# A change to a kernel

A Trainium2 kernel in raw Bass. Each change is traced through the code before it is run; then its result is given, and at the end why.

## The inputs

From the reference program:

~~~python
D_MODEL = 1024
BATCH = 1
SEQ = 512
DEPTH = 2
CONF_WIDTH = 512
CONF_KERNEL = 31
SC_WIDTH = 512
SC_KERNEL = 3
MLA_HEADS = 8
QK_NOPE = 64
QK_ROPE = 32
V_HEAD = 64
Q_LORA = 384
KV_LORA = 256
MLA_WIDTH = MLA_HEADS * V_HEAD
ROPE_THETA = 10000.0
Q_BLOCK = 128
N_BRANCH = 3
LN_EPS = 1e-5
RMS_EPS = 1e-6
DEEPNORM_ALPHA = (2 * DEPTH) ** 0.25
DEEPNORM_BETA = (8 * DEPTH) ** -0.25
ADA_SCALE = 0.5
IN_SIZES = (2 * CONF_WIDTH, CONF_WIDTH, 3 * SC_WIDTH, SC_WIDTH, Q_LORA, KV_LORA, QK_ROPE, MLA_WIDTH, N_BRANCH * D_MODEL)
D_IN = 2 * CONF_WIDTH + CONF_WIDTH + 3 * SC_WIDTH + SC_WIDTH + Q_LORA + KV_LORA + QK_ROPE + MLA_WIDTH + N_BRANCH * D_MODEL
CTX_LEN = 256
GRID_W = 64
N_MIXERS = 2
EXPAND = 2
D_INNER = EXPAND * D_MODEL
MLSTM_HEADS = 4
MLSTM_HEAD_DIM = D_INNER // MLSTM_HEADS
CHUNK = 64
CONV_K = 3
FOURIER_GROUPS = 8
FOURIER_GROUP_DIM = D_INNER // FOURIER_GROUPS
N_MLSTM_LAYERS = (DEPTH + 1) // 2
N_FOURIER_LAYERS = DEPTH // 2
EPS = 1e-6
H = MLSTM_HEADS
def setup_inputs(seed=0):
    out = dict(first_inputs(seed))
    for name, value in second_inputs(seed + 1).items():
        if name != "x":
            out[name + "_2"] = value
    return out
def setup_inputs(seed=0):
    import zlib
    import numpy as np
    out = dict(_drawn_inputs(seed))
    spreads = {}
    factors = {'b_ada': 8.0,
     'conv_a_w': 2.808,
     'conv_a_b': 8.0,
     'ln_a_g': 8.0,
     'ln_a_b': 8.0,
     'q_norm_g': 8.0,
     'kv_norm_g': 8.0,
     'w_uq': 8.0,
     'w_ukv': 4.372,
     'w_c_out': 4.558,
     'm_conv_b_2': 3.446,
     'm_b_i_2': 8.0}
    for name, (base, spread) in spreads.items():
        noise = np.random.default_rng([zlib.crc32(name.encode()), seed]).standard_normal(out[name].shape)
        drawn = base * np.exp(spread * noise) if base else spread * noise
        out[name] = __import__('jax').numpy.asarray(drawn.astype(out[name].dtype))
    for name, factor in factors.items():
        out[name] = (out[name] * factor).astype(out[name].dtype)
    return out
~~~

## The kernel

This version passes the check below. Parts that the changes do not touch are left out, as marked.

~~~python
from contextlib import ExitStack
import numpy as np
import concourse.bass as bass
from concourse import mybir
F32 = mybir.dt.float32
F32R = mybir.dt.float32r
I32 = mybir.dt.int32
ACT = mybir.ActivationFunctionType
ALU = mybir.AluOpType
AX = mybir.AxisListType.X
D = 1024
KT = D // 128
S = 512
L1 = 2
WA = 512
NA = WA // 128
TAPS_A, TAPS_B = 31, 3
HEADS, NOPE, ROPE, VH = 8, 64, 32, 64
QL, KVL = 384, 256
ALPHA = (2 * L1) ** 0.25
LN_EPS, RMS_EPS = 1e-5, 1e-6
THETA = 10000.0
SM_SCALE = (NOPE + ROPE) ** -0.5
CTX = 256
SEQ = CTX + S
GW = 64
GR = S // GW
E2 = 2 * D
MH = 4
DH = E2 // MH
NC = DH // 128
FG = 8
FD = E2 // FG
HP = S // 2 + 2
EPS = 1e-6
# ... lines 36 to 42 stand in the diff
PER_LAYER = 87
PER_HEAD_A, PER_HEAD_B = 9, 12
BASE_A = L1 * PER_LAYER
BASE_B = BASE_A + MH * PER_HEAD_A
BASE_F = BASE_B + MH * PER_HEAD_B
NBLOCKS = BASE_F + 32 + 16
CONV_RATE = 5
TWO_PI_PARTS = [6.28125, float(np.float32(2 * np.pi - 6.28125) // 2.0**-21 * 2.0**-21)]
TWO_PI_PARTS.append(2 * np.pi - sum(TWO_PI_PARTS))
VEC = {}
_at = 0
for _l in range(L1):
    for _n, _w in (("conv_a_w", NA * TAPS_A), ("conv_a_b", NA), ("ln_a_g", NA), ("ln_a_b", NA),
                   ("conv_b_w", NA * TAPS_B), ("q_norm_g", QL // 128), ("kv_norm_g", KVL // 128),
                   ("ln_g", KT), ("ln_b", KT)):
        VEC[_n, _l] = _at
        _at += _w
for _l in range(4):
    VEC["b_ada", _l] = _at
    _at += 3 * KT
for _n, _w in (("norm_g", 2 * KT), ("m_conv_w", 16 * 9), ("m_conv_b", 16), ("m_ln_w", 16),
               ("m_skip", 16), ("norm_f", KT), ("m_b_i", 1), ("m_b_f", 1), ("rope", 4), ("not_first", 1)):
    VEC[_n, 0] = _at
    _at += _w
NVEC = _at
class Count:
    def __init__(self, known):
        self.n, self.at, self.known = 0, {}, known
    def mark(self, *label):
        self.n += 1
        if label:
            assert label not in self.at, label
            self.at[label] = self.n
        return 1
    def also(self, *label):
        assert label not in self.at, label
        self.at[label] = self.n
    def when(self, *label):
        return self.known[label] if self.known is not None else 1
def program(nc, io, known):
    ctx = ExitStack()
    with ctx:
        base = (nc.sbuf_base + 63) // 64 * 64
        names = [0]
        def at(offset, shape, dtype=F32):
            names[0] += 1
            return nc.alloc_sbuf_tensor_at(f"t{names[0]}_{offset}", list(shape), dtype, offset=base + offset)
        def sem(name):
            return ctx.enter_context(nc.semaphore(name))
        KB = 1024
        R_H, R_U, R_W = 0, 16 * KB, 48 * KB
        R_ADA, R_L, R_B = 84 * KB, 92 * KB, 122 * KB
        R_T, R_Q, R_V, R_C = 138 * KB, 148 * KB, 180 * KB, 196 * KB
        T = 2 * KB
        x = at(R_H, [128, KT, S])
        uH, uL = at(R_U, [128, KT, S], F32R), at(R_U + 16 * KB, [128, KT, S], F32R)
        w_raw = [at(R_W + 4 * KB * i, [128, BLK]) for i in range(RING)]
        w_hi = [at(R_W + 4 * KB * (RING + i), [128, BLK], F32R) for i in range(RING)]
        w_lo = [at(R_W + 4 * KB * (2 * RING + i), [128, BLK], F32R) for i in range(RING)]
        ada_raw = [at(R_ADA + T * i, [128, S]) for i in range(2)]
        ada_row = at(136 * KB, [128, S])
        ada_first = [at(o * KB, [128, 2, S]) for o in (*range(92, 133, 4), *range(148, 164, 4), 92, *range(164, 196, 4))]
        q_lat, kv_lat = at(R_L, [128, 3, S]), at(R_L + 3 * T, [128, 2, S])
        qnH, qnL = at(R_L + 5 * T, [128, 3, S], F32R), at(R_L + 8 * T, [128, 3, S], F32R)
# ... lines 107 to 116 left out
        qf, kf = at(R_Q, [96, HEADS, S]), at(R_Q + 16 * KB, [96, HEADS, S])
# ... lines 118 to 142 left out
        banks = [ctx.enter_context(nc.psum_tensor(f"bank{i}", [128, 512], F32)) for i in range(8)]
        x_park = nc.dram_tensor("x_park", [KT, 128, S], F32, kind="Internal").ap()
        pe_done, act_done, dve_done = sem("pe_done"), sem("act_done"), sem("dve_done")
        weights_hi, weights_lo = sem("weights_hi"), sem("weights_lo")
# ... lines 147 to 240 left out
        P, A, Dn = cp.when, ca.when, cd.when
# ... lines 242 to 244 left out
        def B_QL(l): return PER_LAYER * l
# ... lines 246 to 361 left out
        def _(act):
            split = [0]
            def split_to(n):
                while split[0] < min(n, NBLOCKS):
                    b = split[0]
                    act.wait_ge(raw_landed[b % RING], 16 * (b // RING + 1))
                    if b >= RING:
                        act.wait_ge(pe_done, P("block", b - RING))
                    if b in UKV_BLOCKS:
                        act.activation(w_hi[b % RING][:].rearrange("p (t h c) -> p t h c", t=2, h=HEADS),
                                       by_head(w_raw[b % RING]).rearrange("p h t c -> p t h c"), ACT.Copy).then_inc(weights_hi, 1)
                    else:
                        act.activation(w_hi[b % RING][:], w_raw[b % RING][:], ACT.Copy).then_inc(weights_hi, 1)
                    split[0] += 1
            def first_ada(k):
                act.dma_start(ada_first[k][:], io["w_ada"][2 * k:2 * k + 2].rearrange("t p c -> p t c")).then_inc(ada_first_landed[k], 16)
            for k in (0, 2, 8, 10):
                first_ada(k)
                if k == 0:
                    act.dma_start(tmp[2][:].bitcast(I32), io["positions"].partition_broadcast(128)).then_inc(pos_landed, 16)
                    act.wait_ge(c_landed, 16)
                    act.activation(c_t[:], c_in[:], ACT.Tanh, scale=0.5).then_inc(act_done, a("c_tanh"))
            def row_out(half):
                act.wait_ge(pe_done, P("ada_row", half))
                if half:
                    act.wait_ge(pe_done, P("ada_columns", half - 1))
                act.activation(ada_row[0:1, :], banks[6][0:1, :], ACT.Copy).then_inc(act_done, a("ada_row", half))
            for j in range(KT // 2):
                act.dma_start(x[:, j, :], io["x"][j]).then_inc(x_landed[0], 16)
            split_to(3)
            row_out(0)
            def root_ahead():
                act.activation(spare[:], eps_rms[:], ACT.Sqrt).then_inc(act_done, a())
            def layer_out(l, j):
                act.wait_ge(dve_done, Dn(l, "x_norm", j))
                act.activation(x[:, j, :], x[:, j, :], ACT.Identity, bias=V("ln_b", l, j)).then_inc(act_done, a(l, "y", j))
            def u_high(l, j):
                act.wait_ge(dve_done, Dn(l, "u", j))
                if l and j == 0:
                    act.wait_ge(pe_done, P("block", B_Y(l - 1) + 35))
                if l:
                    act.activation(uH[:, j, :], tmp[U_TMP[j % 3]][:], ACT.Identity, bias=scale1[:, 1, j:j + 1]).then_inc(act_done, a(l, "uH", j))
                else:
                    act.activation(uH[:, j, :], tmp[U_TMP[j % 3]][:], ACT.Copy).then_inc(act_done, a(l, "uH", j))
            def norm_squares(tiles, js, cols, label, tmp=tmp, ready=None):
                for j in js:
                    if ready:
                        act.wait_ge(*ready(j))
                    n = 3 if tmp is sq_t else 2
                    if j >= n:
                        act.wait_ge(pe_done, P(*label, "sq", j - n))
                    act.activation(tmp[j % n][:, 0:cols], tiles[:, j, :], ACT.Square).then_inc(act_done, a(*label, "sq", j))
            def norm_std(cols, n, label, tmp=tmp, bank=3):
                act.wait_ge(pe_done, P(*label, "sq", n - 1))
                act.activation(tmp[2][:, 0:cols], banks[bank][:, 0:cols], ACT.Sqrt, bias=eps_rms[:], scale=1.0 / (128 * n))\
                    .then_inc(act_done, a(*label, "std"))
            def norm_high(hi, j, cols, shift, label, tmp=tmp):
                act.wait_ge(dve_done, Dn(*label, "scaled", j))
                act.activation(hi[:, j, :], tmp[3 + j % 2][:, 0:cols], ACT.Identity, bias=shift).then_inc(act_done, a(*label, "uH", j))
            def x_source(l, i): return io["x"][i] if l == 0 else x_park[i]
            for l in range(L1):
                for j in range(KT):
                    if l == 0 and j == KT // 2:
                        row_out(1)
                    u_high(l, j)
# ... lines 427 to 435 stand in the diff
                def evac(dst, bank, label, step, func=ACT.Copy, **kw):
                    act.wait_ge(pe_done, P(*label))
                    act.activation(dst, bank, func, **kw).then_inc(act_done, a(*label))
                    if step is not None:
                        split_to(step + 1 + RING)
                def square(dst, src, label, j, free):
                    if free is not None:
                        act.wait_ge(pe_done, P(*free))
# ... lines 444 to 457 stand in the diff
                for j in range(3):
                    act.wait_ge(dve_done, Dn(l, "qn", j))
                    act.activation(qnH[:, j, :], q_lat[:, j, :], ACT.Copy).then_inc(act_done, a(l, "qnH", j))
                act.wait_ge(pe_done, P(l, "k_rope"))
                split_to(B_KR(l) + 1 + RING)
                act.wait_ge(pe_done, P(l, "kv_sq", 1))
                act.activation(tmp[0][:], banks[2][:], ACT.Sqrt, bias=eps_rms[:], scale=1.0 / KVL).then_inc(act_done, a(l, "kv_std"))
                for h in range(HEADS):
                    evac(qf[0:NOPE, h, :], banks[Q_BANK[h % 4]][0:NOPE, :], (l, "q", h), None)
                    if h == 2:
                        for j in range(2):
                            act.wait_ge(dve_done, Dn(l, "kn", j))
                            act.activation(knH[:, j, :], kv_lat[:, j, :], ACT.Copy).then_inc(act_done, a(l, "knH", j))
                    if h in (2, 5, 7):
                        split_to(B_UQ(l) + RING + (h + 1) * 3 // 8)
                for h in range(HEADS):
                    act.wait_ge(pe_done, P(l, "k", h // 2))
                    act.activation(kf[0:NOPE, h, :], banks[KV_BANK[h // 2 % 2]][NOPE * (h % 2):NOPE * (h % 2 + 1), :], ACT.Copy)\
                        .then_inc(act_done, a(l, "k", h))
                for t in range(4):
                    evac(v_tok[:, t, :], banks[KV_BANK[t % 2]][:], (l, "v", t), None)
                split_to(B_UKV(l) + 2 + RING)
                unit, scored = [0], [0]
                def exp_unit():
                    u = scored[0]
                    if u == len(UNITS):
                        return
                    scored[0] += 1
                    i, h = UNITS[u]
                    n = (i + 1) * 128
                    act.wait_ge(dve_done, Dn(l, "nmax", u))
                    if u >= 2:
                        act.wait_ge(pe_done, P(l, "probs_t", u - 2))
                    act.activation(prob[:, u % 2, 0:n], banks[3 + u % 2][:, 0:n], ACT.Exp, bias=nb[:, u % 2:u % 2 + 1],
                                   scale=SM_SCALE, accum_out=rs[:, u % 4:u % 4 + 1]).then_inc(act_done, a(l, "exp", u))
                def probs_unit():
                    u = unit[0]
                    i, h = UNITS[u]
                    n = (i + 1) * 128
                    act.wait_ge(pe_done, P(l, "probs_t", u))
                    if u >= 2:
                        act.wait_ge(pe_done, P(l, "pv", u - 2))
                    act.activation(prob_t[:, u % 2, 0:n], banks[5][:, 0:n], ACT.Copy).then_inc(act_done, a(l, "probs_t", u))
                    unit[0] += 1
                def o_turn(i):
                    act.wait_ge(pe_done, P(l, "o_t", i))
                    if l:
                        act.wait_ge(x_parked, 16 * KT)
                    act.activation(o_t[:, :, i * 128:(i + 1) * 128], banks[5][:].rearrange("p (c q) -> p c q", c=NA),
                                   ACT.Copy).then_inc(act_done, a(l, "o_t", i))
                def units(step, middle):
                    n = units_of(step)
                    if step == 0:
                        middle()
                        exp_unit()
                        return
                    for k in range(max(n, 1)):
                        exp_unit()
                        if k == 0:
                            middle()
                        if n:
                            if unit[0] > 1 and unit[0] % HEADS == 1:
                                o_turn(unit[0] // HEADS - 1)
                            probs_unit()
                for j in range(NA):
                    def mid(j=j):
                        act.wait_ge(pe_done, P(l, "a2", j))
                        if j >= 2:
                            act.wait_ge(dve_done, Dn(l, "a", j - 2))
                        act.activation(tmp[j % 2][:], banks[0][:], ACT.Tanh, scale=0.5).then_inc(act_done, a(l, "a2", j))
                        split_to(B_A(l) + 2 * j + 1 + RING)
                    units(2 * j, mid)
                    def mid(j=j):
                        act.wait_ge(pe_done, P(l, "a1", j))
                        split_to(B_A(l) + 2 * j + 2 + RING)
                    units(2 * j + 1, mid)
                for j in range(NA):
                    for k, name in enumerate(("xb", "gc", "gb", "bg")):
                        def mid(j=j, k=k, name=name):
# ... lines 537 to 547 left out
                            split_to(B_B(l) + 4 * j + k + 1 + RING)
# ... lines 549 to 551 left out
                for j in range(NA):
                    def mid(j=j):
# ... lines 554 to 559 left out
                        split_to(B_AG(l) + j + 1 + RING)
                    units(24 + j, mid)
                for j in range(NA):
# ... lines 563 to 568 left out
                    split_to(B_CG(l) + j + 1 + RING)
# ... lines 570 to 575 left out
                def merge_gate(j, k):
# ... lines 577 to 584 left out
                    split_to(B_Y(l) + 9 * q + 3 * c + k + 1 + RING)
# ... lines 586 to 615 left out
                for q in range(4):
# ... lines 617 to 624 left out
                    for c in range(2):
                        for k in range(3):
                            act.wait_ge(pe_done, P(l, "yb", 2 * q + c, k))
                            split_to(B_Y(l) + 9 * q + 6 + (3 * c + k + 1) // 2 + RING)
# ... lines 629 to 631 left out
                for j in range(KT):
                    act.wait_ge(pe_done, P(l, "wo", j))
                    split_to(B_O(l) + j + 1 + RING)
# ... lines 635 to 666 left out
            for j in range(KT // 2):
                layer_out(L1 - 1, j)
            for j in range(KT):
                norm_high(uH, j, S, ada[:, 2, j:j + 1], ("n0",))
                if j + KT // 2 < KT:
                    layer_out(L1 - 1, j + KT // 2)
            def xm_out(h, c):
# ... lines 674 to 683 left out
                split_to(AB["x", h, c] + 1 + RING)
# ... lines 685 to 715 left out
            split_to(AB["gates", 0] + 1 + RING - 1)
# ... lines 717 to 735 left out
            for h in range(MH):
# ... lines 737 to 747 left out
                for e in range(NC):
# ... lines 749 to 755 left out
                    if e % 2:
                        split_to(AB["q", h, e // 2] + 1 + RING)
# ... lines 758 to 768 left out
                for e in range(NC):
# ... lines 770 to 773 left out
                    if e % 2:
                        split_to(AB["k", h, e // 2] + 1 + RING)
# ... lines 776 to 809 left out
            for h in range(MH):
# ... lines 811 to 830 left out
                def values(tiles):
                    for t in tiles:
# ... lines 833 to 836 left out
                def o_tanh(i):
# ... lines 838 to 840 left out
                    split_to(B_Z(h) + 2 * i + 1 + RING)
                def z_tanh(i):
                    act.wait_ge(pe_done, P("z", h, i))
                    act.activation(t2[1][:], banks[1][:], ACT.Tanh, scale=0.5).then_inc(act_done, a("z", h, i))
                    split_to(B_Z(h) + 2 * i + 2 + RING)
# ... lines 846 to 887 left out
                for j in range(KT):
# ... lines 889 to 893 left out
                    if j % 2:
                        split_to(B_W(h) + j // 2 + 1 + RING)
# ... lines 896 to 900 left out
            def fu_evac(g):
                for c in range(2):
# ... lines 903 to 906 left out
                    split_to(B_FU(g) + c + 1 + RING)
# ... lines 908 to 913 left out
            def fz_evac(g):
# ... lines 915 to 918 left out
                for c in range(2):
# ... lines 920 to 923 left out
                    split_to(B_FZ(g) + c + 1 + RING)
# ... lines 925 to 937 left out
            for j in range(KT):
                act.wait_ge(pe_done, P("f_out", j))
                split_to(B_FO + 2 * j + 2 + RING)
# ... lines 941 to 948 left out
        def _(dve):
# ... lines 950 to 969 left out
            def first_ada_part(part, tiles=KT):
# ... lines 971 to 973 left out
                for k in range(tiles):
# ... lines 975 to 1055 left out
            def norm_parts(tiles, hi, lo, js, cols, shift, label, tmp=tmp, ready=None):
# ... lines 1057 to 1060 left out
                for j in js:
# ... lines 1062 to 1065 left out
                    dve.scalar_tensor_tensor(tmp[3 + j % 2][:, 0:cols], tiles[:, j, :], scale1[:, 1, j:j + 1], tmp[2][:, 0:cols],
# ... lines 1067 to 1085 left out
            for l in range(L1):
                for j in range(KT + 2 if l == 0 else 0):
                    if j == KT // 2:
                        for i in (j - 2, j - 1):
                            wa(l, "uH", i)
                            low(uL[:, i, :], tmp[U_TMP[i % 3]][:], uH[:, i, :], l, "uL", i)
                        first_ada_part(1)
                        first_ada_part(3, KT // 2)
                        first_half(1)
                    if j < KT:
                        if j >= 3:
                            wd(l, "uL", j - 3)
                        dve.tensor_scalar(tmp[U_TMP[j % 3]][:], x[:, j, :], scale1[:, 0, j:j + 1], ada[:, l, j:j + 1],
                                          ALU.mult, ALU.add).then_inc(dve_done, d(l, "u", j))
                    if j >= 2 and (l or j - 2 not in (KT // 2 - 2, KT // 2 - 1)):
                        wa(l, "uH", j - 2)
                        low(uL[:, j - 2, :], tmp[U_TMP[(j - 2) % 3]][:], uH[:, j - 2, :], l, "uL", j - 2)
                if l == 0:
                    wd()
                    rope_angle()
                    dve.wait_ge(consts_landed, 32)
                    scaled_vectors()
                    wa("rope_sin")
                    dve.tensor_scalar(rope[64:128, :], rope[64:128, :], r_sign, None, ALU.mult).then_inc(dve_done, d("rope"))
                for j in range(KT + 1 if l else 0):
                    if j < KT:
                        if j >= 3:
                            wd(l, "uL", j - 3)
                        dve.scalar_tensor_tensor(tmp[U_TMP[j % 3]][:], x[:, j, :], scale1[:, 0, j:j + 1], tmp[2][:], ALU.mult, ALU.mult)\
                            .then_inc(dve_done, d(l, "u", j))
                    if j:
                        wa(l, "uH", j - 1)
                        dve.scalar_tensor_tensor(uL[:, j - 1, :], tmp[U_TMP[(j - 1) % 3]][:], scale1[:, 1, j - 1:j], uH[:, j - 1, :].bitcast(F32),
                                                 ALU.add, ALU.subtract).then_inc(dve_done, d(l, "uL", j - 1))
                for j in range(KT if l else 0):
                    x_norm(l - 1, j)
                products(B_QL(l) + 1)
                if l == 0:
                    wd()
                    first_ada_part(4)
                    products(B_QL(l) + 2)
                    first_ada_part(5)
                products(B_QL(l) + 3)
                wa(l, "q_std")
                dve.reciprocal(tmp[2][:], tmp[2][:]).then_inc(dve_done, d(l, "q_rstd"))
                wd()
                for j in range(3):
                    dve.scalar_tensor_tensor(q_lat[:, j, :], q_lat[:, j, :], V("q_norm_g", l, j), tmp[2][:],
                                             ALU.mult, ALU.mult).then_inc(dve_done, d(l, "qn", j))
                if l == 0:
                    dve.wait_ge(gate_taken, 2)
                    ada_out(0, 0, 2 * KT, KT)
                    gate_over_alpha(0)
                    cd.also("first_gate")
                for j in range(3):
                    wa(l, "qnH", j)
                    low(qnL[:, j, :], q_lat[:, j, :], qnH[:, j, :], l, "qnL", j)
                products(B_KR(l))
                def rotate(dst, bank, *label):
                    wd()
                    dve.tensor_tensor(tmp[3][64:96, :], bank[64:96, :], rope[64:96, :], ALU.mult).then_inc(dve_done, d())
                    dve.tensor_tensor(tmp[4][64:96, :], bank[96:128, :], rope[96:128, :], ALU.mult).then_inc(dve_done, d())
                    wd()
                    dve.tensor_tensor(dst, tmp[3][64:96, :], tmp[4][64:96, :], ALU.add).then_inc(dve_done, d(*label))
                wp(l, "k_rope")
                rotate(tmp[2][64:96, :], banks[1], l, "k_rope")
                products(B_UQ(l))
                for h in range(HEADS):
                    wp(l, "q", h)
                    rotate(qf[64:96, h, :], banks[Q_BANK[h % 4]], l, "q_pe", h)
                    if h == 1:
                        wa(l, "kv_std")
                        dve.reciprocal(tmp[0][:], tmp[0][:]).then_inc(dve_done, d())
                        wd()
                        for j in range(2):
                            dve.scalar_tensor_tensor(kv_lat[:, j, :], kv_lat[:, j, :], V("kv_norm_g", l, j), tmp[0][:],
                                                     ALU.mult, ALU.mult).then_inc(dve_done, d(l, "kn", j))
                    if h == 3:
                        for j in range(2):
                            wa(l, "knH", j)
                            low(knL[:, j, :], kv_lat[:, j, :], knH[:, j, :], l, "knL", j)
                    if h % 2:
                        products(B_UQ(l) + h // 2 + 1)
                for h in range(HEADS):
                    dve.tensor_copy(kf[64:96, h, :], tmp[2][64:96, :]).then_inc(dve_done, d(l, "k_pe", h))
                wp(l, "v", 3)
                wd()
                dve.memset(a_pad[:, :, 0:PA], 0.0).then_inc(dve_done, d(l, "a_zero"))
                products(B_UKV(l) + 2)
                unit, scored, conv = [0], [0], [0]
                conv_ready = [0]
                def max_unit():
                    u = scored[0]
                    if u == len(UNITS):
                        return
                    scored[0] += 1
                    i, h = UNITS[u]
                    s = banks[3 + u % 2]
                    wp(l, "s", u)
                    dve.tensor_tensor(s[:, i * 128:(i + 1) * 128], s[:, i * 128:(i + 1) * 128], mask[:], ALU.add).then_inc(dve_done, d())
                    wd()
                    dve.tensor_reduce(mx[:, u % 2:u % 2 + 1], s[:, 0:(i + 1) * 128], AX, ALU.max).then_inc(dve_done, d())
                    wd()
                    dve.tensor_scalar(nb[:, u % 2:u % 2 + 1], mx[:, u % 2:u % 2 + 1], -SM_SCALE, None, ALU.mult)\
                        .then_inc(dve_done, d(l, "nmax", u))
                def o_unit(u):
                    i, h = UNITS[u]
                    wp(l, "pv", u)
                    wa(l, "exp", u)
                    dve.reciprocal(ri[:, u % 2:u % 2 + 1], rs[:, u % 4:u % 4 + 1]).then_inc(dve_done, d(l, "rsum", u))
                    wd()
                    if i and h == 0:
                        wp(l, "o_t", i - 1)
                    dve.tensor_scalar(o_rows[:, h * VH:(h + 1) * VH],
                                      banks[6 if u % 2 else 2][:, 0:VH], ri[:, u % 2:u % 2 + 1], None, ALU.mult)\
                        .then_inc(dve_done, d(l, "o", u))
                def conv_a(n):
                    while n and conv[0] < conv_ready[0] * TAPS_A:
                        j, k = conv[0] // TAPS_A, conv[0] % TAPS_A
                        src = a_pad[:, j, k:k + S]
                        if k == 0:
                            wd()
                            dve.tensor_scalar(a_acc[:, j, :], src, V("conv_a_w", l, j * TAPS_A), V("conv_a_b", l, j),
                                              ALU.mult, ALU.add).then_inc(dve_done, d(l, "tap", j, 0))
                        else:
                            wd(l, "tap", j, k - 1)
                            dve.scalar_tensor_tensor(a_acc[:, j, :], src, V("conv_a_w", l, j * TAPS_A + k), a_acc[:, j, :],
                                                     ALU.mult, ALU.add).then_inc(dve_done, d(l, "tap", j, k))
                        conv[0] += 1
                        n -= 1
                def units(step, middle):
                    n = units_of(step)
                    if step == 0:
                        middle()
                        max_unit()
                        products(B_A(l) + 1)
                        return
# ... lines 1223 to 1341 left out
                for j in range(KT):
# ... lines 1343 to 1345 left out
                    held = x if j < KT // 2 else x_old
                    dve.scalar_tensor_tensor(x[:, j, :], banks[j % 2][:], ada[:, l, 2 * KT + j:2 * KT + j + 1], held[:, j, :], ALU.mult, ALU.add)\
# ... lines 1348 to 1531 left out
            for h in range(MH):
                def values(tiles):
                    for t in tiles:
# ... lines 1535 to 1665 left out
        def _(pe):
# ... lines 1667 to 1673 left out
            def chunk(out, tiles, label, ends=()):
                for n, (b, s, xh, xl) in enumerate(tiles):
                    if n == 0 or b != tiles[n - 1][0]:
                        pe.wait_ge(weights_lo, b + 1)
                    wh, wl = w_at(b, s)
                    mm = product(out, wh, wl, xh, xl, n == 0, n == len(tiles) - 1)
                    if b in ends and n + 1 < len(tiles) and tiles[n + 1][0] != b:
                        mm.then_inc(pe_done, p("block", b))
                mm.then_inc(pe_done, p(*label))
                if tiles[-1][0] in ends:
                    cp.also("block", tiles[-1][0])
                for b in ends:
                    pair_columns(b)
            def u_chunk(bank, b, label):
                chunk(bank[:], [(b, k, uH[:, k, :], uL[:, k, :]) for k in range(KT)], label, (b,))
# ... lines 1689 to 1717 left out
                        pe.wait_ge(dve_done, Dn("ada_out", 0) if l else Dn("first_gate"))
                    ada_columns(g % ADA_PARTS, ada_acc[g % 2], ada_taken)
            def sum_rows(bank, tile, n, j, label):
                pe.matmul(bank[:], ones[:], tile, start=(j == 0), stop=(j == n - 1)).then_inc(pe_done, p(*label))
            def context_tile(c):
                b = AB["x", 0, c]
                pe.wait_ge(dve_done, Dn("nc", "uL", KT - 1))
                pe.wait_ge(weights_lo, b + 1)
                for k in range(KT):
                    product(banks[2 + c][:, 0:CTX], *w_at(b, k), cH2[:, k, :], cL2[:, k, :], k == 0, k == KT - 1)
            def norm_sums(js, cols, label, tmp=tmp, bank=3):
                for j in js:
                    pe.wait_ge(act_done, A(*label, "sq", j))
                    tile = sq_t[j % 3] if tmp is sq_t else tmp[j % 2]
                    pe.matmul(banks[bank][:, 0:cols], ones[:], tile[:, 0:cols], start=(j == 0), stop=(j == KT - 1))\
                        .then_inc(pe_done, p(*label, "sq", j))
            def first_scale(half):
                part, k0 = 2 + half, half * KT // 2
                if half:
                    pe.wait_ge(act_done, A("ada_row", 0))
                for k in range(k0, KT):
                    if k % 2 == 0:
                        pe.wait_ge(ada_first_landed[4 * part + k // 2], 16)
                    mm = pe.matmul(banks[6][0:1, :], c_act[:, k, 0:1], ada_first[4 * part + k // 2][:, k % 2, :],
                                   start=(k == k0), stop=(k == KT - 1))
                mm.then_inc(pe_done, p("ada_row", half))
                pe.wait_ge(dve_done, Dn("ada_first", half))
                for j in range(4):
                    o = 4 * half + j
                    pe.matmul(banks[7][:, o:o + 1], ada_acc[half][0][:, 128 * j:128 * (j + 1)], ones[:, 0:1], start=True, stop=True)
                if half:
                    pe.wait_ge(dve_done, Dn("ada_first", part))
                pe.wait_ge(act_done, A("ada_row", half))
                for j in range(4):
                    o = 4 * part + j
                    if half:
                        pe.matmul(banks[7][:, o:o + 1], tmp[4][:, 128 * j:128 * (j + 1)], ones[:, 0:1], start=True, stop=False)
                    mm = pe.matmul(banks[7][:, o:o + 1], ada_row[0:1, 128 * j:128 * (j + 1)], ones[0:1, 0:1], start=not half, stop=True)
                mm.then_inc(pe_done, p("ada_columns", half))
            pe.wait_ge(dve_done, Dn("c_act"))
            first_scale(0)
            for l in range(L1):
                first = [banks[0], banks[1], banks[4]][:2 if l else 3]
                first_chunks(first, B_QL(l), [(l, "q_lat", j) for j in range(3)],
                             lambda k: Dn(l, "uL", k), middle=(lambda: first_scale(1)) if l == 0 else None)
                if l:
                    u_chunk(banks[4], B_QL(l) + 2, (l, "q_lat", 2))
                pe.wait_ge(act_done, A(l, "q_lat", 1))
                u_chunk(banks[1], B_KVL(l), (l, "kv_lat", 0))
                if l == 0:
                    gate_columns(4)
                for j in range(3):
                    pe.wait_ge(act_done, A(l, "q_lat_sq", j))
                    sum_rows(banks[2], tmp[j % 2][:], 3, j, (l, "q_sq", j))
                pe.wait_ge(act_done, A(l, "q_lat", 0))
                u_chunk(banks[0], B_KVL(l) + 1, (l, "kv_lat", 1))
                if l == 0:
                    gate_columns(5)
                pe.wait_ge(act_done, A(l, "kv_lat", 0))
                u_chunk(banks[1], B_KR(l), (l, "k_rope"))
                pe.wait_ge(act_done, A(l, "q_std"))
                for j in range(2):
                    pe.wait_ge(act_done, A(l, "kv_lat_sq", j))
                    sum_rows(banks[2], tmp[j % 2][:], 2, j, (l, "kv_sq", j))
                pe.wait_ge(dve_done, Dn(l, "qnL", 2))
                for h in range(HEADS):
# ... lines 1784 to 1792 stand in the diff
                pe.wait_ge(dve_done, Dn(l, "knL", 1))
                b = B_UKV(l)
                for n in range(HEADS // 2):
                    if n == 0:
                        pe.wait_ge(dve_done, Dn(l, "k_rope"))
                    if n >= 2:
                        pe.wait_ge(act_done, A(l, "k", 2 * n - 3))
                    chunk(banks[KV_BANK[n % 2]][:], [(b + k, n, knH[:, k, :], knL[:, k, :]) for k in range(2)], (l, "k", n))
                for t in range(4):
                    pe.wait_ge(act_done, A(l, "v", t - 2) if t >= 2 else A(l, "k", 5 + 2 * t))
                    for k in range(2):
                        vh, vl = (w[(b + k) % RING][:, HEADS * NOPE:] for w in (w_hi, w_lo))
                        xh, xl = knH[:, k, t * 128:(t + 1) * 128], knL[:, k, t * 128:(t + 1) * 128]
                        mm = product(banks[KV_BANK[t % 2]][:], xh, xl, vh, vl, k == 0, k == 1)
                    mm.then_inc(pe_done, p(l, "v", t))
                cp.also("block", b)
                cp.also("block", b + 1)
                unit, scored = [0], [0]
                def score_unit():
                    u = scored[0]
                    if u == len(UNITS):
                        return
                    scored[0] += 1
                    i, h = UNITS[u]
                    if u == 0:
                        pe.wait_ge(act_done, A(l, "v", 3))
                        pe.wait_ge(dve_done, Dn(l, "k_pe", HEADS - 1))
                    if u >= 2:
                        pe.wait_ge(act_done, A(l, "exp", u - 2))
                    pe.matmul(banks[3 + u % 2][:, 0:(i + 1) * 128], qf[:, h, i * 128:(i + 1) * 128],
                              kf[:, h, 0:(i + 1) * 128], start=True, stop=True).then_inc(pe_done, p(l, "s", u))
                def pv_unit(u):
                    i, h = UNITS[u]
                    pe.wait_ge(act_done, A(l, "probs_t", u))
                    if u >= 2:
                        pe.wait_ge(dve_done, Dn(l, "o", u - 2))
                    for t in range(i + 1):
                        mm = pe.matmul(banks[6 if u % 2 else 2][:, 0:VH], prob_t[:, u % 2, t * 128:(t + 1) * 128],
                                       v_tok[:, t, h * VH:(h + 1) * VH], start=(t == 0), stop=(t == i))
                    mm.then_inc(pe_done, p(l, "pv", u))
                def turn_unit(u):
                    i, h = UNITS[u]
                    if u:
                        pe.wait_ge(act_done, A(l, "probs_t", u - 1))
                    pe.wait_ge(act_done, A(l, "exp", u))
                    for t in range(i + 1):
                        mm = pe.transpose(banks[5][:, t * 128:(t + 1) * 128], prob[:, u % 2, t * 128:(t + 1) * 128], ident[:])
                    mm.then_inc(pe_done, p(l, "probs_t", u))
                def turn_outputs(i):
                    pe.wait_ge(dve_done, Dn(l, "o", 8 * i + 7))
                    pe.wait_ge(act_done, A(l, "probs_t", min(8 * i + 8, 31)))
                    for c in range(NA):
                        mm = pe.transpose(banks[5][:, c * 128:(c + 1) * 128], o_rows[:, c * 128:(c + 1) * 128], ident[:])
                    mm.then_inc(pe_done, p(l, "o_t", i))
                def units(step, middle):
                    n = units_of(step)
                    if step == 0:
                        middle()
                        score_unit()
                        return
                    for k in range(max(n, 1)):
                        score_unit()
                        if k == 0:
                            middle()
                        if n:
                            u = unit[0]
                            tile_done = u > 1 and u % HEADS == 1
# ... lines 1860 to 1867 left out
                for j in range(NA):
                    def mid(j=j):
                        if j:
                            pe.wait_ge(act_done, A(l, "a2", j - 1))
                        else:
                            pe.wait_ge(dve_done, Dn(l, "q_pe", 5))
# ... lines 1874 to 1929 left out
                for q in range(4):
# ... lines 1931 to 1934 left out
                    for c in range(2):
                        jj = 2 * q + c
                        for k in range(3):
# ... lines 1938 to 1948 left out
                            chunk(banks[2 + n % 5][:], [(b, 4 * half + i, xh[:, i, :], xl[:, i, :]) for i in range(NA)],
# ... lines 1950 to 1952 left out
                for j in range(2, KT):
                    pe.wait_ge(dve_done, Dn(l, "r", j - 2))
                    chunk(banks[j % 2][:], [(B_O(l) + j, k, mH[:, k, :], mL[:, k, :]) for k in range(KT)], (l, "wo", j), (B_O(l) + j,))
# ... lines 1956 to 1990 left out
            def xm(h, c):
                if h == 0:
                    free = [(act_done, A("xm", 0, 0))] if c == 3 else []
                elif h == 1 and c == 0:
                    free = [(act_done, A("xm", 0, 2))]
                elif c == 0:
                    free = [(act_done, A("xm", h - 1, 3))]
                elif c == 1 and h > 1:
                    free = [(dve_done, Dn("qcL", h - 1, 2))]
                elif c == 2 and h == 1:
# ... lines 2001 to 2036 left out
            for h in range(MH):
# ... lines 2038 to 2044 left out
                for k in range(NC):
                    pe.wait_ge(xc_low, NC * h + k + 1)
                    for e in range(3):
                        if k == 0:
# ... lines 2049 to 2051 left out
                            elif e == 1:
# ... lines 2053 to 2108 left out
            for h in range(MH):
                def values(tiles):
                    for t in tiles:
                        if t >= 4:
                            pe.wait_ge(dve_done, Dn("vL", h, t - 4))
                        elif t >= 2:
                            pe.wait_ge(act_done, A("g_row", h, 1))
                        elif h:
# ... lines 2117 to 2186 left out
                for j in range(4, KT):
                    pe.wait_ge(dve_done, Dn("x2", h, j - 4))
                    b = B_W(h) + j // 2
                    chunk(banks[W_BANK[j % 4]][:], [(b, 4 * (j % 2) + c, yH[:, c, :], yL[:, c, :]) for c in range(NC)], ("out", h, j),
# ... lines 2191 to 2231 left out
            for j in range(KT):
# ... lines 2233 to 2235 left out
                chunk(banks[j % 2][:], [(b + k // 8, k % 8, fyH[:, k, :], fyL[:, k, :]) for k in range(16)], ("f_out", j), (b, b + 1))
# ... lines 2237 to 2243 left out
def block_of(tiles):
    b = np.zeros((128, BLK), np.float32)
    for i, t in enumerate(tiles):
        b[:, i * 128:(i + 1) * 128] = t
    return b
def layer_blocks(g, l):
# ... lines 2250 to 2258 left out
    uq = g["w_uq"][l].reshape(QL, HEADS, NOPE + ROPE)
    uq = np.concatenate([uq, uq[:, :, NOPE:][:, :, swap]], axis=2).reshape(QL, HEADS * 128)
# ... lines 2261 to 2397 left out
~~~

## The check

Each version is built for the chip and then run in the instruction-level simulator with its race detector on. The run must end, and the outputs must be finite and agree with the reference within bounds. A version can fail by a data race, a semaphore race, a deadlock, NaN or inf, wrong values, a read of memory that it has not written, or a refusal by the build. The simulator fills memory that was never written with NaN and refuses most reads of bytes that still belong to an earlier tile.

## Change 1, to the kernel above

~~~diff
--- before.py
+++ after.py
@@ -36,7 +36,7 @@
 BLK = 1024
 POOL_PIECE = 256
 RING = 3
-Q_BANK = (0, 1, 4, 5)
+Q_BANK = (4, 5, 0, 1)
 KV_BANK = (3, 6)
 U_TMP = (0, 1, 3)
 ADA_PARTS = 3 * D // S
@@ -427,9 +427,7 @@
                 if l == 0:
                     act.wait_ge(dve_done, Dn("rope_angle"))
                     act.activation(rope[64:128, :], tmp[4][64:128, :], ACT.Sin).then_inc(act_done, a("rope_sin"))
-                def layer_saved(l):
-                    for j in range(KT):
-                        layer_out(l, j)
+                def park_layer(l):
                     act.wait_ge(act_done, A(l, "y", KT - 1))
                     for j in range(KT):
                         act.dma_start(x_park[j], x[:, j, :]).then_inc(x_parked, 16)
@@ -444,14 +442,19 @@
                     act.wait_ge(act_done, A(l, label, j))
                     act.activation(dst, src, ACT.Square).then_inc(act_done, a(l, label + "_sq", j))
                 for j in range(3):
-                    evac(q_lat[:, j, :], banks[(0, 1, 4)[j]][:], (l, "q_lat", j), B_QL(l) + j)
-                    if l and j == 1:
-                        layer_saved(l - 1)
+                    made_ahead = l and j == 1
+                    evac(q_lat[:, j, :], banks[(0, 1, 4)[j]][:], (l, "q_lat", j), None if made_ahead else B_QL(l) + j)
+                    if made_ahead:
+                        for i in range(KT):
+                            layer_out(l - 1, i)
+                        split_to(B_QL(l) + j + 1 + RING)
                 for j in range(3):
                     square(tmp[j % 2][:], q_lat[:, j, :], "q_lat", j, (l, "q_sq", j - 2) if j >= 2 else None)
                 evac(kv_lat[:, 0, :], banks[1][:], (l, "kv_lat", 0), B_KVL(l))
                 act.wait_ge(pe_done, P(l, "q_sq", 2))
                 act.activation(tmp[2][:], banks[2][:], ACT.Sqrt, bias=eps_rms[:], scale=1.0 / QL).then_inc(act_done, a(l, "q_std"))
+                if l:
+                    park_layer(l - 1)
                 evac(kv_lat[:, 1, :], banks[0][:], (l, "kv_lat", 1), B_KVL(l) + 1)
                 for j in range(2):
                     square(tmp[j % 2][:], kv_lat[:, j, :], "kv_lat", j, None)
@@ -1784,9 +1787,10 @@
                     if h >= 4:
                         pe.wait_ge(act_done, A(l, "q", h - 4))
                         pe.wait_ge(dve_done, Dn(l, "q_pe", h - 4))
-                    elif h < 2:
+                    elif h == 2:
+                        pe.wait_ge(act_done, A(l, "kv_lat", 1))
+                    elif h == 3:
                         pe.wait_ge(dve_done, Dn(l, "k_rope"))
-                        pe.wait_ge(act_done, A(l, "kv_lat", 1))
                     tiles = [(B_UQ(l) + (3 * h + k) // 8, (3 * h + k) % 8, qnH[:, k, :], qnL[:, k, :]) for k in range(3)]
                     ends = [B_UQ(l) + i for i in range(3) if 3 * h <= 8 * i + 7 < 3 * h + 3]
                     chunk(banks[Q_BANK[h % 4]][:], tiles, (l, "q", h), ends)
~~~

### Trace

1. The diff, hunk by hunk.
 - `Q_BANK` goes from (0, 1, 4, 5) to (4, 5, 0, 1). Heads 0 to 7 now use banks 4, 5, 0, 1, 4, 5, 0, 1.
 - `layer_saved` becomes `park_layer`: the `layer_out` loop leaves it, while the wait on `y` and the eight `x_park` DMAs on `x_parked` stay.
 - For l = 1, j = 1, the `layer_out` calls now precede `split_to(B_QL(l) + j + 1 + RING)`, and `evac` gets step None.
 - `park_layer(l - 1)` now follows the `q_std` Sqrt on ACT.
 - On PE, heads 0 and 1 lose the waits on DVE `k_rope` and ACT `kv_lat 1`. Head 2 gains the `kv_lat 1` wait and head 3 the `k_rope` wait.

2. Layer saving, l = 1. Does moving `split_to` lose a weight block? `evac` with step s calls `split_to(s + 1 + RING)`, and the new explicit call has the same argument, B_QL+5. PE's third q_lat chunk needs block B_QL+2. The call after q_lat 0 reached B_QL+4, so that block is already split. `layer_out` waits on DVE `x_norm`. DVE issues `x_norm` directly after the u loops, before `products` and before `wa(l, "q_std")`, so in the printed lines it does not wait for q_lat 2. No cycle appears.

3. Parking after `q_std`. Does the DMA read final x? `act.wait_ge(act_done, A(l, "y", KT - 1))` uses the layer now passed in, l-1. The eighth `layer_out` carries that label, and act_done counts in order, so all eight tiles are finished. The printed user of the parked data, `o_turn`, waits `x_parked` for 16 * KT = 128, which eight DMAs of 16 still supply. That wait comes long after `q_std` on the same ACT queue, so it cannot block the park. The `q_std` Sqrt overwrites `tmp[2]`, as before, only after ACT has passed every `x_norm` wait. This closes.

4. Heads 0 and 1, banks 4 and 5. Who last read bank 4? ACT evacuates q_lat 2 from it. PE waits `A(l, "q_std")` before the kv sums, and `q_std` is counted after that evacuation. In layer 1, bank 5 last held work of layer 0. PE has passed `Dn(l, "qnL", 2)` and `q_std` by then, which cover the earlier counted DVE and ACT accesses. In layer 0, DVE's `ada_out(0, 0, ...)` precedes `qnL`, so that read is also behind the wait. The dropped waits guarded banks 0 and 1, which these two heads no longer touch.

5. Heads 2 and 3. Head 2 writes bank 0, last holding kv_lat 1, and `elif h == 2` waits ACT `kv_lat 1`. Head 3 writes bank 1, last holding the rotary key. `elif h == 3` waits DVE `k_rope`, which labels the final add of `rotate`, after both bank reads. ACT's kv_lat 0 evacuation was waited for before the k_rope chunk. Both openings hold.

6. Heads 4 to 7. Head 4 reuses bank 4 after `q 0` and `q_pe 0`. Head 6 reuses bank 0 after `q 2` and `q_pe 2`. Head 7 reuses bank 1 after `q 3` and `q_pe 3`. The index h - 4 matches the period of four, so the order inside the loop is sound. ACT reads partitions 0 to 63 and DVE 64 to 127, hence different quadrants; the Trainium skill's PSUM page says different quadrants of one bank may be used together.

7. The hand-over of the Q banks to the next stage. Last users: bank 4 head 4, bank 5 head 5, bank 0 head 6, bank 1 head 7. In the old table, banks 0 and 1 ended with heads 4 and 5, and banks 4 and 5 with heads 6 and 7.
 Bank 4 is reused by `score_unit` (`banks[3 + u % 2]`) at u = 1. At u = 0 it had waited `k_pe` 7, issued on DVE after every rotate, and ACT `v` 3. That closes bank 4, and bank 5's `turn_unit` comes later still.

8. Bank 0. ACT's `mid` reads `banks[0]` after `P(l, "a2", j)`, so PE's a2 chunk writes bank 0. PE's `units(0, mid)` runs `middle()` first and `score_unit()` second, so the `k_pe` 7 wait does not precede the j = 0 chunk. That `mid` has `pe.wait_ge(dve_done, Dn(l, "q_pe", 5))`, unchanged. Label 5 fitted the old table, where heads 4 and 5 were the last in banks 0 and 1. Now bank 0 is last read by `rotate(qf[64:96, 6, :], banks[Q_BANK[2]], ...)`, that is `q_pe` 6.
 Is DVE head 6 ordered before the a2 chunk some other way? PE's earlier explicit DVE waits are `q_pe` 3 (head 7) and `knL` 1, which DVE issues after head 3's rotate. Its k and v chunks wait on ACT `k` and `v`. ACT's head copies, k copies and v copies wait on PE; the only DVE wait there is `kn`, issued after head 1. None of these implies `q_pe` 6.

9. Two indirect orders remain to be tested. `chunk` waits `weights_lo` for its block, and if DVE made the low halves in `products(B_UKV(l) + 2)`, which follows head 7, that would order the write. The body of `products` and the `weights_lo` producer are left out. The printed hints (`POOL_PIECE`, a separate semaphore, `pair_columns(b)` paced by blocks, `ada_acc`, `ada_taken`) fit ada products on DVE and weight lows on another engine. The explicit `q_pe` 5 wait would also have been needless in the old code if the low half already ordered it. `pair_columns` waits are left out too, but the k and v blocks only use `cp.also` or a chunk with no ends, so PE calls it last at head 7. The printed lines supply no order.

10. Bank 1. The a1 chunk is in step 1, after step 0's `score_unit` waited `k_pe` 7, so head 7's rotate is finished. ACT's head 6 copy from bank 0 is also finished: PE waited ACT `k` and `v` counts that follow it. The open pair is only DVE's two reads of bank 0, partitions 64 to 127, against the 128-partition a2 write. The PSUM page says a TensorE write and a VectorE read of one bank and quadrant must be ordered by semaphore.

11. Weighing. The saving move and the opening waits close. What stays is the a2 write of bank 0 behind `q_pe` 5, while the last bank 0 reader is `q_pe` 6, in both layers. A detector that follows semaphore order should report it whatever the timing, unless an unseen wait covers it. The forecast is a data race on PSUM bank 0.

Verdict before the run: it fails with a data race (chance of passing: 22 in 100).

### Result

The version failed with a data race.

~~~text
PsumBankConflict: PSUM bank conflict (core 0): PE WRITE(bank0) and the earlier DVE READ(bank0) both use PSUM bank 0, partitions 64-95, and nothing orders them: the earlier instruction is DVE instruction #132 and engine PE is only synchronized with DVE instructions through #129.
Prior Instruction I-5635 : DVE TensorTensor wait:S[dve_done]>=117 out=[dt.float32@t62_147456_110_set+32768:[[512, 32], [1, 512]]] in=[dt.float32@bank0_set+32768:[[512, 32], [1, 512]], dt.float32@t77_200704_125_set+32768:[[512, 32], [1, 512]]] op=AluOpType.mult  update:S[dve_done]++1
Current Instruction I-10568 :  PE Matmult wait:S[weights_lo]>=12 out=[dt.float32@bank0_set:[[512, 128], [1, 512]]] in=[dt.float32r@t2_16384_50_set:[[4096, 128], [1, 512]], dt.float32r@t9_69632_57_set:[[1024, 128], [1, 128]]] start_tensor_calc=True stop_tensor_calc=False tile_size=(128, 128) tile_position=(0, 0) 
~~~

## Trying a fix

Step 8 found it. DVE #132 is head 6's first product, reading bank 0; #129 is likely head 5's add, labelled `q_pe` 5. `weights_lo` >= 12 means block 11, `B_A(0)`: the layer 0 a2 write. Its wait must name `q_pe` 6.

~~~diff
--- before.py
+++ after.py
@@ -1875,5 +1875,5 @@
                             pe.wait_ge(act_done, A(l, "a2", j - 1))
                         else:
-                            pe.wait_ge(dve_done, Dn(l, "q_pe", 5))
+                            pe.wait_ge(dve_done, Dn(l, "q_pe", 6))
                         u_chunk(banks[0], B_A(l) + 2 * j, (l, "a2", j))
                     units(2 * j, mid)
~~~

`q_pe` 6 labels the add after both DVE reads of bank 0, so the a2 write is ordered in both layers. DVE head 6 needs only PE's `q` 6 and the earlier `products`, all likely fed by PE work before this wait, so no cycle is expected. Bank 1 is covered by `k_pe` 7 in step 0. No count changes. The remaining risk is a left-out line that relied on the old bank order or parking place. Chance of passing: 90 in 100.

The patched version passed the check.

The run confirms that with `q_pe` 6 nothing is reported in either layer; it was not run on a chip. The patch cures the fault and keeps every hunk. "needs only PE's `q` 6 and the earlier `products`" is false: DVE's queue first passes `wa(l, "kv_std")` and `wa(l, "knH", j)`. How `products` is fed was a guess at left-out lines.

## Why change 1 failed

Rule, from the Trainium skill's PSUM page and the message: two engines that use one bank and quadrant need an order by semaphore. Before the change, heads 4 and 5 were the last in banks 0 and 1, so the fixed index 5 covered both. By that page a chip would raise `PSUM_COLLISION` when the two accesses overlap, so it could be harmed too; not run.

The trace in hindsight. Step 8 decided it, by setting the fixed wait against the new last reader of bank 0. One side remark in step 3 is false: `o_turn` does not use the parked data, since it copies `banks[5]` into `o_t` and only waits on `x_parked`; the printed reader of `x_park` is `x_source`, and the verdict does not rest on this. Step 8's list of earlier DVE waits leaves out `Dn(l, "k_rope")` before the first k chunk, which DVE issues before any head and so changes nothing.

Step 9 rested on left-out producers of `weights_lo`; the message settles it, since PE had waited for that block and still was not ordered behind the read. Step 4 rests on left-out bank users for `ada_out` and layer 0's bank 5, and step 10 on an unprinted bank for a1. The patched version keeps the order of banks that both steps argue about, with head 7 last in bank 1, and its simulator run raised nothing there, though that settles nothing for a chip.

To carry over. When a change alters which PSUM bank each piece of work uses, find each engine's last access to every bank again, and check that the later waits, such as one naming the fixed index `q_pe` 5, still cover it.
